# A change to a kernel

A Trainium2 kernel in raw Bass. Each change is traced through the code before it is run; then its result is given, and at the end why.

## The inputs

From the reference program:

~~~python
D_MODEL = 1024
BATCH = 1
SEQ = 512
DEPTH = 2
CHUNK = 64
MEM_LEN = 256
EPS = 1e-6
NEG_INF = -1e30
A_Q_HEADS = 8
A_KV_HEADS = 2
A_HEAD_DIM = 64
A_WINDOW = 128
A_WIN_CHUNKS = A_WINDOW // CHUNK
A_WIDTH = A_Q_HEADS * A_HEAD_DIM
B_HEADS = 4
B_KEY_DIM = 128
B_VAL_DIM = 128
B_WIDTH = B_HEADS * B_VAL_DIM
ROT_BASE = 10000.0
C_WIDTH = D_MODEL
C_CONV = 3
X_HEADS = 4
X_HEAD_DIM = D_MODEL // X_HEADS
EVEN_SPLITS = (A_WIDTH,
               A_KV_HEADS * A_HEAD_DIM,
               A_KV_HEADS * A_HEAD_DIM,
               A_WIDTH,
               B_HEADS * B_KEY_DIM,
               B_HEADS * B_KEY_DIM,
               B_WIDTH,
               B_WIDTH)
EVEN_IN = sum(EVEN_SPLITS)
EVEN_SPLIT_POINTS = tuple(int(p) for p in np.cumsum(EVEN_SPLITS)[:-1])
MIX_WIDTH = A_WIDTH + B_WIDTH
ODD_IN = 4 * C_WIDTH
N_EVEN = (DEPTH + 1) // 2
N_ODD = DEPTH // 2
DEPTH_2 = 1
POOL_WINDOWS = (2, 4, 8, 16)
POOL_GROUPS = 4
POOL_GROUP_DIM = D_MODEL // 8
MLA_HEADS = 8
def setup_inputs(seed=0):
    out = dict(first_inputs(seed))
    for name, value in second_inputs(seed + 1).items():
        if name != "x":
            out[name + "_2"] = value
    return out
def setup_inputs(seed=0):
    import zlib
    import numpy as np
    out = dict(_drawn_inputs(seed))
    spreads = {}
    factors = {'e_norm': 3.01,
     'e_sink': 64.0,
     'o_norm': 2.917,
     'o_conv_b': 3.846,
     'c_norm': 8.0,
     'c_mem_norm': 8.0,
     'gate_b_2': 6.28,
     'q_norm_g_2': 5.214,
     'kv_norm_g_2': 5.827,
     'mem_norm_g_2': 8.0,
     'b_router_group_2': 64.0,
     'b_router_expert_2': 31.384,
     'pool_scale_2': 8.0,
     'ffn_norm_g_2': 4.813}
    for name, (base, spread) in spreads.items():
        noise = np.random.default_rng([zlib.crc32(name.encode()), seed]).standard_normal(out[name].shape)
        drawn = base * np.exp(spread * noise) if base else spread * noise
        out[name] = __import__('jax').numpy.asarray(drawn.astype(out[name].dtype))
    for name, factor in factors.items():
        out[name] = (out[name] * factor).astype(out[name].dtype)
    return out
~~~

## The kernel

This version passes the check below. Parts that the changes do not touch are left out, as marked.

~~~python
from contextlib import ExitStack
import numpy as np
import concourse.bass as bass
from concourse import mybir
F32 = mybir.dt.float32
F32R = mybir.dt.float32r
I32 = mybir.dt.int32
ALU = mybir.AluOpType
ACT = mybir.ActivationFunctionType
AX = mybir.AxisListType
P = 128
T = 512
TT = T // P
D = 1024
KT = D // P
MEM = 256
MT = MEM // P
# ... lines 18 to 20 left out
RING = 3
BANKS = 4
# ... lines 23 to 53 left out
UNIT0, ACC0, RELEASE = {}, {}, []
# ... lines 55 to 71 left out
def build(nc, stream, x_in, mem_in, mem2_in, vectors, tables, decay, window, causal, pool_edge, positions, ident_in,
          router_w, router_b, iota_in, slot_in, before_in, w_gu, w_dn, out):
    ctx = ExitStack()
    with ctx:
        def sb(name, shape, dt=F32):
            return ctx.enter_context(nc.sbuf_tensor(name, shape, dt))
        def sem(name):
            return ctx.enter_context(nc.semaphore(name))
        w_ring = sb("w_ring", [P, RING, D])
        hi_ring = sb("hi_ring", [P, RING, D], F32R)
        lo_ring = sb("lo_ring", [P, RING, D], F32R)
        X = sb("X", [P, KT, T])
        xa_hi = sb("xa_hi", [P, KT, T], F32R)
        xa_lo = sb("xa_lo", [P, KT, T], F32R)
        yb_hi = sb("yb_hi", [P, KT, T], F32R)
        yb_lo = sb("yb_lo", [P, KT, T], F32R)
        cm_hi = sb("cm_hi", [P, 5 * T], F32R)
        cm_lo = sb("cm_lo", [P, 5 * T], F32R)
        U = sb("U", [P, KT, T])
        arena = sb("arena", [P, 11264])
        sumsq = sb("sumsq", [P, T])
        RB = sb("RB", [P, T])
        RBm = sb("RBm", [P, MEM])
        sq = sb("sq", [P, 2, T])
        ident = sb("ident", [P, P])
        ones = sb("ones", [P, P])
# ... lines 98 to 102 left out
        eps = sb("eps", [P, 1])
# ... lines 104 to 111 left out
        G = ps("G", [P, BANKS, T])
        S = ps("S", [P, 2, T])
        TR = ps("TR", [P, T])
        O = ps("O", [P, T])
        def V(name, j):
            return vec[:, VECTORS[name][0] + j:VECTORS[name][0] + j + 1]
        def A(lo, *shape):
            n = int(np.prod(shape))
            v = arena[:, lo:lo + n]
            if len(shape) == 2:
                v = v.rearrange("p (a b) -> p a b", a=shape[0])
            return v
# ... lines 124 to 127 left out
        landed = [sem(f"unit_landed{i}") for i in range(RING)]
# ... lines 129 to 137 left out
        col_full = sem("norm_cols")
        col_root = sem("norm_root")
        diag = sem("norm_diag")
        bc_full = sem("norm_bc")
        rb_ready = sem("norm_ready")
        gate_done = sem("gate_done")
        y_ready = sem("y_ready")
        y_high = sem("y_high")
        y_low = sem("y_low")
        s_full = sem("score_full")
        s_max = sem("score_max")
        s_exp = sem("score_exp")
        s_norm = sem("score_norm")
        t_full = sem("prob_t")
        pt_ready = sem("prob_t_ready")
        o_full = sem("o_full")
        o_free = sem("o_free")
        dve_order = sem("dve_order")
        sd_ready = sem("decayed_ready")
        sd_full = sem("decay_scores")
        rsq = sem("ret_square")
# ... lines 159 to 165 stand in the diff
        edge_land = sem("edge_landed")
        pos_land = sem("positions_landed")
        consts = sem("consts")
# ... lines 169 to 216 left out
        YB = {}
# ... lines 218 to 221 left out
        YL = {}
# ... lines 223 to 231 left out
        GB = {}
# ... lines 233 to 240 left out
        bv = A(4096, 4, T)
        swaP, swaPT = A(6144, 2, T), A(7168, 2, T)
        decayT = A(1024, 4, T)
        retSD = A(6144, 4, T)
        ret_root, ret_rinv = A(3072, T), A(3584, T)
        e_gs, e_y32, e_gl = A(8192, 2, T), A(9216, 2, T), A(10240, 2, T)
        bq, bk = U[:, 0:4, :], U[:, 4:8, :]
        Umem = U[:, 0:4, :].rearrange("p a (b c) -> p (a b) c", c=MEM)
        xk, xv = A(0, KT, MEM), A(2048, 2, D)
        xP, xPT = A(4096, 2, T), [A(5120, 4, T), A(7168, 4, T)]
# ... lines 251 to 259 left out
        mP, mPT = A(8064, 2, T), A(9088, 4, T)
        qn, kn = U[:, 0:4, :], U[:, 4:8, :]
        b_gl, b_gs, b_tmp = A(8064, 2, T), A(9088, 2, T), A(10112, T)
# ... lines 263 to 271 stand in the diff
        r_t = [A(512 + 128 * i, 4, 32) for i in range(8)]
        r_s = [A(1536 + 4 * i, 4) for i in range(16)]
        gu_w = [A(4096, KT, 512), A(0, KT, 512)]
# ... lines 275 to 277 left out
        before = A(10624, P)
# ... lines 279 to 284 left out
        sel_t = [yb_hi[:, 2 + i, :] for i in range(2)]
        ys_hi = yb_hi[:, 4:6, :]
        ys_lo = yb_hi[:, 6:8, :]
# ... lines 288 to 303 stand in the diff
                    sp.wait_ge(low, r * RING + (s + 1 - RING))
                    sp.dma_start(w_ring[:, s, :],
                                 stream[bass.ds(r * RING + s, 1)].rearrange("a p n -> (a p) n")
                                 ).then_inc(landed[s], 16)
            sp.wait_ge(evac, ACC0["g_mem"] + 16)
            sp.dma_start(gu_w[0], w_gu[0]).then_inc(ex_gu[0], 16)
            sp.dma_start(dn_w[0], w_dn[0]).then_inc(ex_dn[0], 16)
            sp.wait_ge(low, UNITS_PADDED)
            sp.dma_start(dn_w[1], w_dn[1]).then_inc(ex_dn[1], 16)
            sp.wait_ge(flag, 1)
            sp.dma_start(gu_w[1], w_gu[1]).then_inc(ex_gu[1], 16)
            def pair_loads(it, r):
                for e in range(2):
                    sp.wait_ge(gu_full, it * 2 + (e - 1))
                    sp.dma_start(gu_w[e], w_gu[bass.ds(r * 2 + e, 1)].rearrange("a p k n -> (a p) k n")
                                 ).then_inc(ex_gu[e], 16)
                sp.wait_ge(dn_full, it * 2)
# ... lines 321 to 329 left out
            for f in range(KT):
                sp.wait_ge(fin, f + 1)
                sp.dma_start(out[:, f, :], U[:, f, :]).then_inc(stored, 16)
            sp.wait_ge(stored, 16 * KT)
        @block.gpsimd
        def _(pool):
            nc.gpsimd.memset(ones[:, :], 1.0).then_inc(consts, 1)
            nc.gpsimd.memset(eps[:, :], EPS).then_inc(consts, 1)
            def lows(first, last):
                with pool.Fori(first // RING, last // RING) as r:
                    for s in range(RING):
                        pool.wait_ge(high, r * RING + (s + 1))
                        nc.gpsimd.tensor_tensor(lo_ring[:, s, :], w_ring[:, s, :], hi_ring[:, s, :],
                                                ALU.subtract).then_inc(low, 1)
            lows(0, UNITS_PADDED)
# ... lines 345 to 351 stand in the diff
                    m = state["high"]
                    act.wait_ge(landed[m % RING], 16 * (m // RING + 1))
                    if m >= RING:
                        kind, value = RELEASE[m - RING]
                        act.wait_ge(full if kind == "full" else used, value)
                    nc.scalar.activation(hi_ring[:, m % RING, :], w_ring[:, m % RING, :], ACT.Copy).then_inc(high, 1)
                    state["high"] += 1
            def unit_done(name, i):
                highs_through(UNIT0[name] + i + RING)
            def norm_tile(name, f, src, gain, dst, ready):
                i, base, sbase, n, w, split = NB[name]
                act.wait_ge(*ready)
                if base + f >= 2:
                    act.wait_ge(ssq, base + f - 1)
                if f == 0 and i > 0:
                    act.wait_ge(bc_full, i)
                nc.scalar.activation(sq[:, (base + f) % 2, 0:w], src, ACT.Square).then_inc(xsq, 1)
                if split:
                    nc.scalar.activation(dst, src, ACT.Identity, scale=gain).then_inc(xhi, 1)
            def norm_root(name, width):
                i, _, _, n, w, _ = NB[name]
                act.wait_ge(col_full, i + 1)
                nc.scalar.activation(root[:, 0:w // P], O[:, 0:w // P], ACT.Sqrt, bias=eps[:, :],
                                     scale=1.0 / width).then_inc(col_root, 1)
            def exps(u, heads, width, scale, probs, sink=False):
# ... lines 377 to 379 left out
                for h in range(heads):
                    i = nc.scalar.activation(probs[:, u % 2, h * width:(h + 1) * width],
                                             S[:, u % 2, h * width:(h + 1) * width], ACT.Exp,
                                             bias=nb[:, u % 2, h:h + 1], scale=scale,
# ... lines 384 to 386 left out
                i.then_inc(s_exp, 1)
# ... lines 388 to 393 left out
            def high_of(ready, src, dst):
                act.wait_ge(*ready)
                nc.scalar.activation(dst, src, ACT.Copy).then_inc(y_high, 1)
# ... lines 397 to 405 stand in the diff
                    unit_done(name, i)
            def swa_exp(u):
                t = u % TT
                exps(u, 2, P if t == 0 else 2 * P, 64 ** -0.5, swaP, sink=True)
            def swa_copy(u):
# ... lines 411 to 437 stand in the diff
                norm_root(name, D)
            def residual(stage, norm, gain, split=True):
# ... lines 440 to 445 left out
            def cross(i, norm):
                for name, k in ((f"k{i}", 8), (f"v{i}a", 4), (f"v{i}b", 4), (f"q{i}", 8)):
                    for j in range(k):
                        unit_done(name, j)
                        if name[0] == "k" and j == 0:
                            norm_root(norm, D)
                base = SU[f"x{i}"]
# ... lines 453 to 470 stand in the diff
            norm_root("o", D)
            for f in range(KT):
# ... lines 473 to 502 left out
            for half in range(2):
                for name, k in ((f"uv{half}", 1), (f"uk{half}", 1), (f"uq{half}", 3)):
                    for j in range(k):
                        unit_done(name, j)
# ... lines 507 to 525 stand in the diff
            unit_done("pool_w", 0)
            for g in range(4):
                high_of((evac, ACC0["pool_w"] + g + 1), p_y32[:, g % 2, :], yb_hi[:, 4 + g, :])
            def branch(stage, g0, bias):
                for f in range(0, KT, 2):
                    for e in range(2):
# ... lines 532 to 541 stand in the diff
            base = SU["x2"]
# ... lines 543 to 553 stand in the diff
                        high_of((o_full, OB["x2"] + j + 1), O[:, :], yb_hi[:, j, :])
            branch("g_mem", GB["mem"], "gate_b2")
# ... lines 556 to 565 left out
            for i in range(2 * TT):
                act.wait_ge(tm_full, i + 1)
                t, c = divmod(i, 2)
                nc.scalar.activation(tok_hi[:, t, c * T:(c + 1) * T], G[:, i % BANKS, :], ACT.Copy).then_inc(tm_hi, 1)
# ... lines 570 to 575 left out
            def take_tokens(it, b):
# ... lines 577 to 580 left out
                nc.scalar.activation(sel_t[b], TR[:, :], ACT.Copy).then_inc(st_ready, 1)
            def pair(it, b, more=True):
                act.wait_ge(gu_full, it * 2 + 2)
                nc.scalar.activation(silu_g, O[:, 0:2 * P], ACT.Silu).then_inc(eh_silu, 1)
                act.wait_ge(ws_ready, it + 1)
                for c in range(2):
                    act.wait_ge(dn_full, it * 2 + (c + 1))
                    nc.scalar.activation(ys_hi[:, c, :], G[:, 2 + c, :], ACT.Copy,
                                         scale=wslot[:, b:b + 1]).then_inc(ys_h, 1)
# ... lines 590 to 608 left out
        def _(dve):
            dve.wait_ge(consts, 2)
            dve.wait_ge(boot, 80)
# ... lines 612 to 617 left out
            def do(ins):
                note(ins)
                settle()
            def norm_tile(name, f, src, gain, hi, lo):
                i, base, sbase, n, w, split = NB[name]
                if split:
                    dve.wait_ge(xhi, sbase + f + 1)
                    nc.vector.scalar_tensor_tensor(lo, src, gain, hi, ALU.mult, ALU.subtract).then_inc(xlo, 1)
                dve.wait_ge(xsq, base + f + 1)
                if f == 0:
                    if i:
                        dve.wait_ge(col_full, i)
                    nc.vector.tensor_copy(sumsq[:, 0:w], sq[:, (base + f) % 2, 0:w]).then_inc(ssq, 1)
                else:
                    dve.wait_ge(ssq, base + f)
                    nc.vector.tensor_tensor(sumsq[:, 0:w], sumsq[:, 0:w], sq[:, (base + f) % 2, 0:w],
                                            ALU.add).then_inc(ssq, 1)
            def norm_cols(name, dst):
                i, _, _, n, w, _ = NB[name]
                dve.wait_ge(col_root, i + 1)
                do(nc.vector.reciprocal(dst[:, 0:w // P], root[:, 0:w // P]))
                for t in range(w // P):
                    ins = nc.vector.tensor_scalar(sq[:, 0, t * P:(t + 1) * P], ident[:, :], dst[:, t:t + 1], None,
                                                  ALU.mult)
                    if t < w // P - 1:
                        note(ins)
                ins.then_inc(diag, 1)
            def norm_bc(name, dst):
                i, _, _, n, w, _ = NB[name]
                dve.wait_ge(bc_full, i + 1)
                nc.vector.tensor_copy(dst[:, 0:w], TR[:, 0:w]).then_inc(rb_ready, 1)
                dve.wait_ge(rb_ready, i + 1)
# ... lines 650 to 654 left out
            def scaled(a, dst, by, w=T):
                take(a)
                nc.vector.tensor_tensor(dst, G[:, a % BANKS, 0:w], by, ALU.mult).then_inc(evac, 1)
            def by_token(a, dst, col):
                take(a)
                nc.vector.tensor_scalar(dst, G[:, a % BANKS, 0:T], col, None, ALU.mult).then_inc(evac, 1)
# ... lines 661 to 701 left out
            def normalise(u, heads, width, probs, sink=False):
                dve.wait_ge(s_exp, u + 1)
# ... lines 704 to 712 left out
                ins.then_inc(s_norm, 1)
            yl = {"high": 0, "low": 0}
            def low_of(src, hi, lo, signal):
# ... lines 716 to 722 stand in the diff
            norm_end("e", rc, RB)
            note(nc.vector.tensor_tensor(cosT, cosT, RB[:, :], ALU.mult))
# ... lines 725 to 731 left out
            nc.vector.tensor_tensor(ak[64:P, 1, :], G[64:P, a % BANKS, :], RB[64:P, :], ALU.mult).then_inc(evac, 1)
# ... lines 733 to 748 left out
            def swa_max(u):
                j, t = divmod(u, TT)
# ... lines 751 to 788 stand in the diff
                norm_end(name, rcm, RBm)
            def residual(stage, norm, gain):
                for f in range(KT):
                    a = ACC0[stage] + f
                    take(a)
                    nc.vector.tensor_tensor(X[:, f, :], X[:, f, :], G[:, a % BANKS, :], ALU.add).then_inc(evac, 1)
# ... lines 795 to 799 left out
            dve.wait_ge(mem_land[0], 16)
            mem_norm("m0", Umem, "m_norm0")
            residual("e_out", "c0", "c_norm0")
            def cross(i, norm):
# ... lines 804 to 810 left out
                for j in range(KT):
                    scaled(ACC0[f"q{i}"] + j, U[:, j, :], RB[:, :])
                base = SU[f"x{i}"]
# ... lines 814 to 825 stand in the diff
            do(nc.vector.memset(c_z[:, 0:2], 0.0))
            for f in range(KT):
# ... lines 828 to 839 left out
                dve.wait_ge(gate_done, g + 1)
                nc.vector.tensor_tensor(c_y32[:, f % 2, :], c_cv, c_gs[:, g % 2, :], ALU.mult).then_inc(y_ready, 1)
                low_of(c_y32[:, f % 2, :], yb_hi[:, f, :], yb_lo[:, f, :], y_low)
            dve.wait_ge(mem_land[1], 16)
# ... lines 844 to 896 left out
            for half in range(2):
                if half:
                    dve.wait_ge(o_full, 24 + 4)
# ... lines 900 to 905 left out
                for e in range(2):
                    a = ACC0[f"uq{half}"] + 4 + 2 * e
                    take(a + 1)
                    nc.vector.tensor_tensor(sq[:, 0, :], G[:, a % BANKS, :], cosq, ALU.mult).then_inc(evac, 1)
                    do(nc.vector.tensor_tensor(sq[:, 1, :], G[:, (a + 1) % BANKS, :], sinq, ALU.mult))
                    dve.wait_ge(evac, a + 1)
                    nc.vector.tensor_tensor(qrope[:, e, :], sq[:, 0, :], sq[:, 1, :], ALU.add).then_inc(evac, 1)
                    dve.wait_ge(evac, a + 2)
# ... lines 914 to 927 stand in the diff
                scaled(a, b_gl[:, g % 2, :], RB[:, :])
                dve.wait_ge(gate_done, g + 1)
# ... lines 930 to 935 stand in the diff
            settle()
            for g in range(4):
# ... lines 938 to 950 left out
                nc.vector.tensor_tensor(y[:, 0:16], y[:, 0:16], pu[:, 16:32], ALU.subtract).then_inc(y_ready, 1)
# ... lines 952 to 958 left out
            def branch(stage, g0, last=False):
                for f in range(0, KT, 2):
# ... lines 961 to 963 left out
                    for e in range(2):
                        dve.wait_ge(gate_done, g0 + f + e + 1)
# ... lines 966 to 970 left out
                        if last:
                            ins.then_inc(y_ready, 1)
                            dve.wait_ge(y_ready, YB["merged"] + f + e + 1)
# ... lines 974 to 981 stand in the diff
                by_token(ACC0["v2"] + m, v2t[:, m, :], rcm[:, m:m + 1])
            for j in range(4):
                scaled(ACC0["xq"] + j, q2[:, j, :], RB[:, :])
            base = SU["x2"]
# ... lines 986 to 995 stand in the diff
                        low_of(O[:, :], yb_hi[:, j, :], yb_lo[:, j, :], o_free)
            branch("g_mem", GB["mem"], last=True)
# ... lines 998 to 1067 left out
            def take_tokens(it, b):
                dve.wait_ge(ws_full, it + 1)
                nc.vector.tensor_copy(wslot[0:SLOTS, b:b + 1], O[0:SLOTS, 0:1]).then_inc(ws_half, 1)
# ... lines 1071 to 1124 left out
        def _(pe):
            pe.wait_ge(consts, 2)
            pe.wait_ge(boot, 80)
            def mm(*args, **kw):
                return nc.tensor.matmul(*args, **kw)
# ... lines 1130 to 1135 left out
            def bank_free(a):
                if a >= BANKS:
                    pe.wait_ge(evac, a - BANKS + 1)
            def unit_ready(n):
                pe.wait_ge(low, n + 1)
            def tile(name, i, hi, lo, w=T, acc=None, k0=0, k=KT, part=0, ready=None):
                n = UNIT0[name] + i
                a = ACC0[name] + i if acc is None else acc
                unit_ready(n)
                bank_free(a)
                for kk in range(k):
                    if ready:
                        pe.wait_ge(*ready(kk))
                    b = part * k + kk
                    ins = three(G[:, a % BANKS, 0:w], n, slice(b * P, (b + 1) * P), hi[:, k0 + kk, 0:w],
                                lo[:, k0 + kk, 0:w], kk == 0, kk == k - 1)
                ins.then_inc(full, 1)
# ... lines 1153 to 1170 left out
            def norm_cols(name):
                i, base, _, n, w, _ = NB[name]
                pe.wait_ge(ssq, base + n)
                for t in range(w // P):
                    ins = mm(O[:, t:t + 1], sumsq[:, t * P:(t + 1) * P], ones[:, 0:1], start=True, stop=True)
                ins.then_inc(col_full, 1)
            def norm_bc(name):
                i, _, _, _, w, _ = NB[name]
                pe.wait_ge(diag, i + 1)
                mm(TR[:, 0:w], ones[:, :], sq[:, 0, 0:w], start=True, stop=True).then_inc(bc_full, 1)
            def norm(name):
                norm_cols(name)
                norm_bc(name)
# ... lines 1184 to 1186 left out
            def transposed(u, probs, blocks):
                pe.wait_ge(s_norm, u + 1)
# ... lines 1189 to 1194 left out
            def scores_free(u):
                if u >= 2:
                    pe.wait_ge(s_exp, u - 1)
# ... lines 1198 to 1218 left out
            def swa_scores(u):
                j, t = divmod(u, TT)
                scores_free(u)
                k0 = max(0, t - 1) * P
                w = P if t == 0 else 2 * P
                for h in range(2):
                    ins = mm(S[:, u % 2, h * w:(h + 1) * w], aq[:, j, t * P:(t + 1) * P], ak[:, h, k0:k0 + w],
                             start=True, stop=True)
                ins.then_inc(s_full, 1)
            def swa_values(u):
                j, t = divmod(u, TT)
                pe.wait_ge(pt_ready, u + 1)
                if t == 0 and j:
                    pe.wait_ge(y_ready, j)
# ... lines 1233 to 1237 left out
                                 swaPT[:, u % 2, b * P:(b + 1) * P], start=b == 0, stop=b == 2 * len(kts) - 1)
                if t == TT - 1:
                    ins.then_inc(o_full, 1)
# ... lines 1241 to 1282 stand in the diff
                    if j == 0:
                        norm_cols(norm_name)
                    if j == 1:
# ... lines 1286 to 1293 left out
                ob = {0: 8, 1: 16}[i]
                def scores(u):
                    hp, t = divmod(u, TT)
                    scores_free(base + u)
                    for h in range(2):
                        for d in range(2):
                            j = 2 * (2 * hp + h) + d
# ... lines 1301 to 1324 stand in the diff
            norm_cols("o")
            tile("conv", 1, xa_hi, xa_lo)
# ... lines 1327 to 1334 stand in the diff
            tile("qd", 0, xa_hi, xa_lo, ready=low_ready("mix"))
            norm_cols("mix")
            tile("qd", 1, xa_hi, xa_lo)
# ... lines 1338 to 1347 left out
            for half in range(2):
# ... lines 1349 to 1365 left out
                pe.wait_ge(evac, ACC0[f"uq{half}"] + 8)
                def scores(u):
                    h, t = divmod(u, TT)
                    hh = h % 4
                    q, w = slice(t * P, (t + 1) * P), P * (t + 1)
                    scores_free(base + u)
                    s = S[:, (base + u) % 2, 0:w]
# ... lines 1373 to 1382 stand in the diff
                        if h:
                            pe.wait_ge(o_free, 16 + h)
                        for kt in range(TT):
                            ins = mm(O[:, kt * P:T], vh[:, kt, (h % 4) * P:(h % 4 + 1) * P], mPT[:, kt, kt * P:T],
                                     start=kt == 0, stop=kt == TT - 1)
                        ins.then_inc(o_full, 1)
            for f in range(KT):
                tile("br_mla", 2 * f, xa_hi, xa_lo)
                tile("br_mla", 2 * f + 1, yb_hi, yb_lo,
# ... lines 1392 to 1397 stand in the diff
            def branch(stage, k0, ready):
                for f in range(0, KT, 2):
                    a = ACC0[stage] + 2 * f
                    for e in range(2):
                        tile(stage, f // 2 * 3 + e, xa_hi, xa_lo, acc=a + e)
# ... lines 1403 to 1409 stand in the diff
            for j in range(4):
                tile("xq", j, xa_hi, xa_lo)
            pe.wait_ge(evac, ACC0["xq"] + 4)
            pe.wait_ge(rb_ready, NB["m2"][0] + 1)
            base = SU["x2"]
            def scores2(u):
                hp, t = divmod(u, TT)
                scores_free(base + u)
                for h in range(2):
                    j = 2 * hp + h
                    ins = mm(S[:, (base + u) % 2, h * MEM:(h + 1) * MEM], q2[:, j, t * P:(t + 1) * P],
# ... lines 1421 to 1430 stand in the diff
                    for h in range(2):
                        j = 2 * hp + h
                        if j:
                            pe.wait_ge(o_free, 24 + j)
# ... lines 1435 to 1437 left out
                        ins.then_inc(o_full, 1)
# ... lines 1439 to 1448 left out
            for i in range(2 * TT):
                t, c = divmod(i, 2)
                if i >= BANKS:
                    pe.wait_ge(tm_lo, i - BANKS + 1)
# ... lines 1453 to 1537 left out
def lay_out_stream(i):
# ... lines 1539 to 1541 left out
    aq, ak, av, ag, bq, bk, bv, bg = split(i["e_w_in"][0], (512, 128, 128, 512, 512, 512, 512, 512))
# ... lines 1543 to 1566 left out
    for half in range(2):
# ... lines 1568 to 1632 left out
def kernel(**inputs):
# ... lines 1634 to 1658 left out
    args = [nc.dram_tensor(f"in_{k}_dram", v.shape, mybir.dt.from_np(v.dtype), kind="ExternalInput").ap() for k, v in arrays.items()]
# ... lines 1660 to 1668 left out
~~~

## The check

Each version is built for the chip and then run in the instruction-level simulator with its race detector on. The run must end, and the outputs must be finite and agree with the reference within bounds. A version can fail by a data race, a semaphore race, a deadlock, NaN or inf, wrong values, a read of memory that it has not written, or a refusal by the build. The simulator fills memory that was never written with NaN and refuses most reads of bytes that still belong to an earlier tile.

## Change 1, to the kernel above

~~~diff
--- before.py
+++ after.py
@@ -159,7 +159,7 @@
         rsum = sem("ret_sum")
         rroot = sem("ret_root")
         boot = sem("boot_loads")
-        x_land = sem("x_landed")
+        x_land = [sem(f"x_landed{f}") for f in range(KT)]
         mem_land = [sem(f"mem_landed{i}") for i in range(3)]
         decay_land = sem("decay_landed")
         mla_land = sem("mla_tables_landed")
@@ -263,9 +263,9 @@
         pu, pa, pb_ = A(0, T + 16), A(528, T + 16), A(1056, T + 16)
         edge = A(1600, 4, 16)
         p_y32 = A(1664, 2, T)
-        m2raw, q2 = A(0, KT, MEM), A(0, 4, T)
-        k2t, v2t = A(2048, 4, MEM), A(3072, 2, T)
-        P2, PT2 = A(4096, 2, T), [A(5120, 4, T), A(5120, 4, T)]
+        m2raw, q2 = A(2816, KT, MEM), A(2816, 4, T)
+        k2t, v2t = A(0, 4, MEM), A(1024, 2, T)
+        P2, PT2 = A(4864, 2, T), [A(5888, 4, T), A(5888, 4, T)]
         rw = A(0, KT, 36)
         r_b, r_iota = A(288, 36), A(324, 32)
         r_lg = A(356, 4, 36)
@@ -288,16 +288,24 @@
         xg = U[:, 0:2, :].rearrange("p a (b c) -> p (a b) c", c=P)
         hid = U[:, 2, :].rearrange("p (j e s) -> p j e s", j=2, e=2)
         silu_g = RB[:, 0:2 * P]
+        def ret_o(h):
+            return O[:, :] if h % 2 == 0 else TR[:, :]
+        def ret_sums(h):
+            return G[:, (ACC0["e_bg"] + h + 2) % BANKS, :]
+        def x_o(j):
+            return O[:, :] if j < 4 or j % 2 == 0 else TR[:, :]
         block = ctx.enter_context(nc.Block())
         @block.sync
         def _(sp):
             sp.dma_start(vec[:, :], vectors).then_inc(boot, 16)
+            sp.dma_start(w_ring[:, 0, :], stream[0]).then_inc(landed[0], 16)
+            for f in range(KT):
+                sp.dma_start(X[:, f, :], x_in[:, f, :]).then_inc(x_land[f], 16)
             sp.dma_start(ident[:, :], ident_in).then_inc(boot, 16)
-            sp.dma_start(X[:, :, :], x_in).then_inc(x_land, 16)
             sp.dma_start(cosT, tables[0]).then_inc(boot, 16)
             sp.dma_start(sinT, tables[1]).then_inc(boot, 16)
             sp.dma_start(RBm[:, :], window).then_inc(boot, 16)
-            for n in range(RING):
+            for n in range(1, RING):
                 sp.dma_start(w_ring[:, n, :], stream[n]).then_inc(landed[n], 16)
             with sp.Fori(1, UNITS_PADDED // RING) as r:
                 for s in range(RING):
@@ -345,7 +353,6 @@
         @block.scalar
         def _(act):
             act.wait_ge(consts, 2)
-            act.wait_ge(boot, 80)
             state = {"high": 0}
             def highs_through(n):
                 while state["high"] <= min(n, UNITS_PADDED - 1):
@@ -397,9 +404,11 @@
             def gate(acc, g, logits, result, func, bias=0.0):
                 act.wait_ge(evac, acc + 1)
                 nc.scalar.activation(result[:, g % 2, :], logits[:, g % 2, :], func, bias=bias).then_inc(gate_done, 1)
+            act.wait_ge(boot, 80)
             for f in range(KT):
-                norm_tile("e", f, X[:, f, :], V("e_norm", f), xa_hi[:, f, :], (x_land, 16))
-            highs_through(RING - 1)
+                norm_tile("e", f, X[:, f, :], V("e_norm", f), xa_hi[:, f, :], (x_land[f], 16))
+                if f % 3 == 0:
+                    highs_through(f // 3)
             norm_root("e", D)
             for name, k in (("e_aq", 4), ("e_ak", 1), ("e_bq", 4), ("e_bk", 4), ("e_av", 1), ("e_bv", 4)):
                 for i in range(k):
@@ -411,27 +420,38 @@
                 w = 256 if u % TT == 0 else 512
                 copy_t(u, swaPT[:, u % 2, 0:w], w)
             swa_exp(0)
+            swa_exp(1)
             for u in range(16):
-                if u + 1 < 16:
-                    swa_exp(u + 1)
+                j, t = divmod(u, TT)
+                if t == 0 and j:
+                    high_of((y_ready, YB["swa"] + j), e_y32[:, (j - 1) % 2, :], yb_hi[:, j - 1, :])
+                swa_copy(u)
+                if u + 2 < 16:
+                    swa_exp(u + 2)
                 if u == 14:
                     act.dma_start(decayT, decay).then_inc(decay_land, 16)
-                swa_copy(u)
-                if u % TT == TT - 1:
-                    j = u // TT
+                if t == 0:
                     unit_done("e_ag", j)
                     gate(ACC0["e_ag"] + j, GB["ag"] + j, e_gl, e_gs, ACT.Silu)
-                    high_of((y_ready, YB["swa"] + j + 1), e_y32[:, j % 2, :], yb_hi[:, j, :])
+            high_of((y_ready, YB["swa"] + 4), e_y32[:, 1, :], yb_hi[:, 3, :])
+            def ret_finish(h):
+                act.wait_ge(rsum, h + 1)
+                nc.scalar.activation(ret_root, ret_sums(h), ACT.Sqrt, bias=eps[:, :], scale=1.0 / P).then_inc(rroot, 1)
+            def ret_high(h):
+                high_of((y_ready, YB["ret"] + h + 1), e_y32[:, h % 2, :], yb_hi[:, 4 + h, :])
             for h in range(4):
+                unit_done("e_bg", h)
+                gate(ACC0["e_bg"] + h, GB["bg"] + h, e_gl, e_gs, ACT.Silu)
+                if h:
+                    ret_finish(h - 1)
                 act.wait_ge(o_full, 4 + h + 1)
                 if h == 3:
                     act.dma_start(Umem, mem_in).then_inc(mem_land[0], 16)
-                nc.scalar.activation(sq[:, 0, :], O[:, :], ACT.Square).then_inc(rsq, 1)
-                unit_done("e_bg", h)
-                gate(ACC0["e_bg"] + h, GB["bg"] + h, e_gl, e_gs, ACT.Silu)
-                act.wait_ge(rsum, h + 1)
-                nc.scalar.activation(ret_root, TR[:, :], ACT.Sqrt, bias=eps[:, :], scale=1.0 / P).then_inc(rroot, 1)
-                high_of((y_ready, YB["ret"] + h + 1), e_y32[:, h % 2, :], yb_hi[:, 4 + h, :])
+                nc.scalar.activation(sq[:, 0, :], ret_o(h), ACT.Square).then_inc(rsq, 1)
+                if h:
+                    ret_high(h - 1)
+            ret_finish(3)
+            ret_high(3)
             def mem_norm(name, raw, landed_sem, gain):
                 for f in range(KT):
                     norm_tile(name, f, raw[:, f, :], V(gain, f), mem_hi[:, f, :], (landed_sem, 16))
@@ -453,18 +473,17 @@
                 def one(u):
                     exps(base + u, 2, MEM, 256 ** -0.5, xP)
                 one(0)
+                one(1)
                 for u in range(8):
-                    if u + 1 < 8:
-                        one(u + 1)
                     hp, t = divmod(u, TT)
                     copy_t(base + u, xPT[hp][:, :, t * P:(t + 1) * P], T, True)
-                    if u == 7:
-                        pass
-                for j in range(KT):
-                    high_of((o_full, OB[f"x{i}"] + j + 1), OBANK(j), yb_hi[:, j, :])
+                    if u + 2 < 8:
+                        one(u + 2)
+                    if u >= 4:
+                        high_of((o_full, OB[f"x{i}"] + u - 3), x_o(u - 4), yb_hi[:, u - 4, :])
+                for j in range(4, KT):
+                    high_of((o_full, OB[f"x{i}"] + j + 1), x_o(j), yb_hi[:, j, :])
             OB = {"x0": 8, "x1": 16, "mla": 24, "x2": 32}
-            def OBANK(j):
-                return O[:, :]
             cross(0, "c0")
             act.dma_start(Umem, mem_in).then_inc(mem_land[1], 16)
             residual("o0", "o", "o_norm")
@@ -507,19 +526,22 @@
                 def one(u):
                     exps(base + u, 1, P * (u % TT + 1), 192 ** -0.5, mP)
                 one(16 * half)
+                one(16 * half + 1)
                 for u in range(16 * half, 16 * half + 16):
-                    if u + 1 < 16 * half + 16:
-                        one(u + 1)
                     t = u % TT
                     copy_t(base + u, mPT[:, 0:t + 1, t * P:(t + 1) * P], P * (t + 1), True)
+                    if u + 2 < 16 * half + 16:
+                        one(u + 2)
                     if t == TT - 1:
                         j = u // TT
                         high_of((o_full, OB["mla"] + j + 1), O[:, :], yb_hi[:, j, :])
             act.dma_start(edge, pool_edge).then_inc(edge_land, 16)
+            act.dma_start(m2raw, mem2_in).then_inc(mem_land[2], 16)
             for f in range(KT):
                 unit_done("br_mla", 2 * f)
                 gate(ACC0["br_mla"] + 2 * f, GB["mla"] + f, b_gl, b_gs, ACT.Sigmoid, V("gate_b1", f))
                 unit_done("br_mla", 2 * f + 1)
+            mem_norm("m2", m2raw, mem_land[2], "m2_norm")
             for g in range(4):
                 unit_done("pool", g)
                 high_of((y_ready, YB["pooled"] + g + 1), p_y32[:, g % 2, :], yb_hi[:, g, :])
@@ -532,10 +554,7 @@
                         unit_done(stage, f // 2 * 3 + e)
                         gate(ACC0[stage] + 2 * f + e, g0 + f + e, b_gl, b_gs, ACT.Sigmoid, V(bias, f + e))
                     unit_done(stage, f // 2 * 3 + 2)
-            act.wait_ge(y_low, YL["y_pool"] + 4)
-            act.dma_start(m2raw, mem2_in).then_inc(mem_land[2], 16)
             branch("g_pool", GB["pool"], "gate_b0")
-            mem_norm("m2", m2raw, mem_land[2], "m2_norm")
             for name in ("k2", "v2", "xq"):
                 for j in range(4):
                     unit_done(name, j)
@@ -543,11 +562,12 @@
             def one2(u):
                 exps(base + u, 2, MEM, P ** -0.5, P2)
             one2(0)
+            one2(1)
             for u in range(8):
-                if u + 1 < 8:
-                    one2(u + 1)
                 hp, t = divmod(u, TT)
                 copy_t(base + u, PT2[0][:, :, t * P:(t + 1) * P], T, True)
+                if u + 2 < 8:
+                    one2(u + 2)
                 if t == TT - 1:
                     for e in range(2):
                         j = 2 * hp + e
@@ -716,7 +736,6 @@
                 yl["high"] += 1
                 dve.wait_ge(y_high, yl["high"])
                 nc.vector.tensor_tensor(lo, src, hi, ALU.subtract).then_inc(signal, 1)
-            dve.wait_ge(x_land, 16)
             swa_m = RBm
             for f in range(KT):
                 norm_tile("e", f, X[:, f, :], V("e_norm", f), xa_hi[:, f, :], xa_lo[:, f, :])
@@ -751,38 +770,54 @@
                 sink = vec[:, VECTORS["sink"][0] + 2 * j:VECTORS["sink"][0] + 2 * j + 2]
                 w = P if t == 0 else 2 * P
                 maxima(u, 2, w, 64 ** -0.5, swa_m[:, 256 - w:256], 0, sink)
+            def swa_low(j):
+                low_of(e_y32[:, j % 2, :], yb_hi[:, j, :], yb_lo[:, j, :], y_low)
             swa_max(0)
+            swa_max(1)
             for u in range(16):
-                if u + 1 < 16:
-                    swa_max(u + 1)
                 j, t = divmod(u, TT)
                 normalise(u, 2, P if t == 0 else 2 * P, swaP, sink=True)
+                if u + 2 < 16:
+                    swa_max(u + 2)
+                g = GB["ag"] + j
+                if t == 0:
+                    scaled(ACC0["e_ag"] + j, e_gl[:, g % 2, :], RB[:, :])
+                    if j:
+                        swa_low(j - 1)
                 if t == TT - 1:
-                    g = GB["ag"] + j
-                    scaled(ACC0["e_ag"] + j, e_gl[:, g % 2, :], RB[:, :])
                     dve.wait_ge(gate_done, g + 1)
                     dve.wait_ge(o_full, j + 1)
                     nc.vector.tensor_tensor(e_y32[:, j % 2, :], O[:, :], e_gs[:, g % 2, :],
                                             ALU.mult).then_inc(y_ready, 1)
-                    low_of(e_y32[:, j % 2, :], yb_hi[:, j, :], yb_lo[:, j, :], y_low)
+            swa_low(3)
             dve.wait_ge(decay_land, 16)
+            def ret_y(h):
+                g = GB["bg"] + h
+                dve.wait_ge(rroot, h + 1)
+                do(nc.vector.reciprocal(ret_rinv, ret_root))
+                do(nc.vector.tensor_tensor(e_y32[:, h % 2, :], ret_o(h), ret_rinv, ALU.mult))
+                dve.wait_ge(gate_done, g + 1)
+                nc.vector.tensor_tensor(e_y32[:, h % 2, :], e_y32[:, h % 2, :], e_gs[:, g % 2, :],
+                                        ALU.mult).then_inc(y_ready, 1)
+            def ret_low(h):
+                low_of(e_y32[:, h % 2, :], yb_hi[:, 4 + h, :], yb_lo[:, 4 + h, :], y_low)
             n = 0
             for h in range(4):
+                g = GB["bg"] + h
+                scaled(ACC0["e_bg"] + h, e_gl[:, g % 2, :], RB[:, :])
                 for jt in range(TT):
                     w = T - jt * P
                     dve.wait_ge(sd_full, n + 1)
                     nc.vector.tensor_tensor(retSD[:, n % 4, 0:w], S[:, n % 2, 0:w], decayT[:, h, 0:w],
                                             ALU.mult).then_inc(sd_ready, 1)
                     n += 1
-                g = GB["bg"] + h
-                scaled(ACC0["e_bg"] + h, e_gl[:, g % 2, :], RB[:, :])
-                dve.wait_ge(rroot, h + 1)
-                do(nc.vector.reciprocal(ret_rinv, ret_root))
-                do(nc.vector.tensor_tensor(e_y32[:, h % 2, :], O[:, :], ret_rinv, ALU.mult))
-                dve.wait_ge(gate_done, g + 1)
-                nc.vector.tensor_tensor(e_y32[:, h % 2, :], e_y32[:, h % 2, :], e_gs[:, g % 2, :],
-                                        ALU.mult).then_inc(y_ready, 1)
-                low_of(e_y32[:, h % 2, :], yb_hi[:, 4 + h, :], yb_lo[:, 4 + h, :], y_low)
+                if h > 1:
+                    ret_low(h - 2)
+                if h:
+                    ret_y(h - 1)
+            ret_low(2)
+            ret_y(3)
+            ret_low(3)
             def mem_norm(name, raw, gain):
                 for f in range(KT):
                     norm_tile(name, f, raw[:, f, :], V(gain, f), mem_hi[:, f, :], mem_lo[:, f, :])
@@ -814,12 +849,15 @@
                 def top(u):
                     maxima(base + u, 2, MEM, 256 ** -0.5)
                 top(0)
+                top(1)
                 for u in range(8):
-                    if u + 1 < 8:
-                        top(u + 1)
                     normalise(base + u, 2, MEM, xP)
-                for j in range(KT):
-                    low_of(O[:, :], yb_hi[:, j, :], yb_lo[:, j, :], o_free)
+                    if u + 2 < 8:
+                        top(u + 2)
+                    if u >= 5:
+                        low_of(x_o(u - 5), yb_hi[:, u - 5, :], yb_lo[:, u - 5, :], o_free)
+                for j in range(3, KT):
+                    low_of(x_o(j), yb_hi[:, j, :], yb_lo[:, j, :], o_free)
             cross(0, "c0")
             residual("o0", "o", "o_norm")
             norm_end("o", rc, RB)
@@ -914,14 +952,17 @@
                 def top(u):
                     t = u % TT
                     maxima(base + u, 1, P * (t + 1), 192 ** -0.5, maskc, P * t)
+                def mla_low(j):
+                    low_of(O[:, :], yb_hi[:, j, :], yb_lo[:, j, :], o_free)
                 top(16 * half)
+                top(16 * half + 1)
                 for u in range(16 * half, 16 * half + 16):
-                    if u + 1 < 16 * half + 16:
-                        top(u + 1)
                     normalise(base + u, 1, P * (u % TT + 1), mP)
-                    if u % TT == TT - 1:
-                        j = u // TT
-                        low_of(O[:, :], yb_hi[:, j, :], yb_lo[:, j, :], o_free)
+                    if u + 2 < 16 * half + 16:
+                        top(u + 2)
+                    if u % TT == 1 and u > 16 * half + 1:
+                        mla_low(u // TT - 1)
+                mla_low(4 * half + 3)
             for f in range(KT):
                 g = GB["mla"] + f
                 a = ACC0["br_mla"] + 2 * f
@@ -930,6 +971,8 @@
                 take(a + 1)
                 nc.vector.tensor_tensor(U[:, f, :], G[:, (a + 1) % BANKS, :], b_gs[:, g % 2, :],
                                         ALU.mult).then_inc(evac, 1)
+            dve.wait_ge(mem_land[2], 16)
+            mem_norm("m2", m2raw, "m2_norm")
             dve.wait_ge(edge_land, 16)
             for z in (pu, pa, pb_):
                 note(nc.vector.memset(z[:, 0:16], 0.0))
@@ -974,8 +1017,6 @@
                         else:
                             do(ins)
             branch("g_pool", GB["pool"])
-            dve.wait_ge(mem_land[2], 16)
-            mem_norm("m2", m2raw, "m2_norm")
             for j in range(4):
                 scaled(ACC0["k2"] + j, k2t[:, j, :], RBm[:, :], MEM)
             for m in range(MT):
@@ -986,10 +1027,11 @@
             def top2(u):
                 maxima(base + u, 2, MEM, P ** -0.5)
             top2(0)
+            top2(1)
             for u in range(8):
-                if u + 1 < 8:
-                    top2(u + 1)
                 normalise(base + u, 2, MEM, P2)
+                if u + 2 < 8:
+                    top2(u + 2)
                 if u % TT == TT - 1:
                     for e in range(2):
                         j = u // TT * 2 + e
@@ -1241,42 +1283,55 @@
             pe.wait_ge(evac, ACC0["e_bv"] + 4)
             pe.wait_ge(rb_ready, 1)
             swa_scores(0)
+            swa_scores(1)
             for u in range(16):
-                if u + 1 < 16:
-                    swa_scores(u + 1)
+                if u % TT == 0:
+                    tile("e_ag", u // TT, xa_hi, xa_lo)
                 transposed(u, swaP, 2 if u % TT == 0 else 4)
+                if u + 2 < 16:
+                    swa_scores(u + 2)
                 swa_values(u)
-                if u % TT == TT - 1:
-                    tile("e_ag", u // TT, xa_hi, xa_lo)
-            pe.wait_ge(s_norm, 16)
-            n = 0
+            def ret_scores(m):
+                h, jt = divmod(m, TT)
+                w = T - jt * P
+                if m >= 2:
+                    pe.wait_ge(sd_ready, m - 1)
+                mm(S[:, m % 2, 0:w], bk[:, h, jt * P:(jt + 1) * P], bq[:, h, jt * P:T], start=True,
+                   stop=True).then_inc(sd_full, 1)
+            def ret_sum(h):
+                bank_free(ACC0["e_bg"] + h + 2)
+                pe.wait_ge(rsq, h + 1)
+                mm(ret_sums(h), ones[:, :], sq[:, 0, :], start=True, stop=True).then_inc(rsum, 1)
+            pe.wait_ge(s_exp, 16)
+            ret_scores(0)
+            ret_scores(1)
             for h in range(4):
-                def ret_scores(m, jt):
-                    w = T - jt * P
-                    if m >= 2:
-                        pe.wait_ge(sd_ready, m - 1)
-                    mm(S[:, m % 2, 0:w], bk[:, h, jt * P:(jt + 1) * P], bq[:, h, jt * P:T], start=True,
-                       stop=True).then_inc(sd_full, 1)
-                ret_scores(4 * h, 0)
-                if h == 0:
-                    pe.wait_ge(y_ready, 4)
-                else:
-                    pe.wait_ge(y_ready, 4 + h)
+                if h > 1:
+                    pe.wait_ge(rroot, h - 1)
+                tile("e_bg", h, xa_hi, xa_lo)
+                if h:
+                    ret_sum(h - 1)
+                pe.wait_ge(y_ready, (4, 4, 5, 6)[h])
                 for jt in range(TT):
-                    if jt + 1 < TT:
-                        ret_scores(4 * h + jt + 1, jt + 1)
-                    pe.wait_ge(sd_ready, 4 * h + jt + 1)
-                    ins = mm(O[:, jt * P:T], bv[:, jt, h * P:(h + 1) * P], retSD[:, (4 * h + jt) % 4, 0:T - jt * P],
+                    m = 4 * h + jt
+                    pe.wait_ge(sd_ready, m + 1)
+                    ins = mm(ret_o(h)[:, jt * P:T], bv[:, jt, h * P:(h + 1) * P], retSD[:, m % 4, 0:T - jt * P],
                              start=jt == 0, stop=jt == TT - 1)
-                ins.then_inc(o_full, 1)
-                tile("e_bg", h, xa_hi, xa_lo)
-                pe.wait_ge(rsq, h + 1)
-                mm(TR[:, :], ones[:, :], sq[:, 0, :], start=True, stop=True).then_inc(rsum, 1)
-            norm("m0")
-            def project(stage, hi, lo, base=None, sems=None):
+                    if jt == TT - 1:
+                        ins.then_inc(o_full, 1)
+                    if m + 2 < 16:
+                        ret_scores(m + 2)
+            ret_sum(3)
+            def project(stage, hi, lo, base=None, sems=None, beside=None):
                 for f in range(KT):
+                    if stage == "e_out" and f in (0, 1):
+                        pe.wait_ge(rroot, f + 3)
                     tile(stage, f, hi, lo, ready=(lambda kk: (sems, base + kk + 1)) if f == 0 else None)
-            project("e_out", yb_hi, yb_lo, YL["swa"], y_low)
+                    if beside and f == 2:
+                        norm_cols(beside)
+                    if beside and f == 3:
+                        norm_bc(beside)
+            project("e_out", yb_hi, yb_lo, YL["swa"], y_low, beside="m0")
             def cross(i, norm_name):
                 for j in range(KT):
                     tile(f"k{i}", j, mem_hi, mem_lo, MEM)
@@ -1301,24 +1356,25 @@
                             ins = mm(S[:, (base + u) % 2, h * MEM:(h + 1) * MEM], U[:, j, t * P:(t + 1) * P],
                                      xk[:, j, :], start=d == 0, stop=d == 1)
                     ins.then_inc(s_full, 1)
-                def values(hp):
+                def values(j):
+                    hp, h = divmod(j // 2, 2)
                     pe.wait_ge(pt_ready, base + 4 * hp + 4)
-                    for h in range(2):
-                        for d in range(2):
-                            j = 2 * (2 * hp + h) + d
-                            if j:
-                                pe.wait_ge(o_free, ob - 8 + j)
-                            for m in range(MT):
-                                ins = mm(O[:, :], xv[:, m, j * P:(j + 1) * P], xPT[hp][:, 2 * h + m, :],
-                                         start=m == 0, stop=m == MT - 1)
-                            ins.then_inc(o_full, 1)
+                    if j:
+                        pe.wait_ge(o_free, ob - 8 + (j if j < 5 else j - 1))
+                    for m in range(MT):
+                        ins = mm(x_o(j), xv[:, m, j * P:(j + 1) * P], xPT[hp][:, 2 * h + m, :],
+                                 start=m == 0, stop=m == MT - 1)
+                    ins.then_inc(o_full, 1)
                 scores(0)
+                scores(1)
                 for u in range(8):
-                    if u + 1 < 8:
-                        scores(u + 1)
                     transposed(base + u, xP, 4)
-                values(0)
-                values(1)
+                    if u + 2 < 8:
+                        scores(u + 2)
+                    if u >= 4:
+                        values(u - 4)
+                for j in range(4, KT):
+                    values(j)
             cross(0, "c0")
             project("o0", yb_hi, yb_lo, 0, o_free)
             tile("conv", 0, xa_hi, xa_lo, ready=low_ready("o"))
@@ -1327,8 +1383,7 @@
             norm_bc("o")
             for i in range(2, 32):
                 tile("conv", i, xa_hi, xa_lo)
-            norm("m1")
-            project("o_out", yb_hi, yb_lo, YL["conv"], y_low)
+            project("o_out", yb_hi, yb_lo, YL["conv"], y_low, beside="m1")
             cross(1, "c1")
             project("o1", yb_hi, yb_lo, 8, o_free)
             norm("f1")
@@ -1373,10 +1428,11 @@
                     mm(s, qn[:, hh, q], kn[:, hh, 0:w], start=True, stop=False)
                     mm(s, qrope[:, hh // 2, q], krope[:, hh % 2, 0:w], start=False, stop=True).then_inc(s_full, 1)
                 scores(16 * half)
+                scores(16 * half + 1)
                 for u in range(16 * half, 16 * half + 16):
-                    if u + 1 < 16 * half + 16:
-                        scores(u + 1)
                     transposed(base + u, mP, u % TT + 1)
+                    if u + 2 < 16 * half + 16:
+                        scores(u + 2)
                     if u % TT == TT - 1:
                         h = u // TT
                         pe.wait_ge(pt_ready, base + u + 1)
@@ -1392,6 +1448,7 @@
                      ready=(lambda kk: (o_free, 16 + kk + 1)) if f == 0 else None)
             for g in range(4):
                 tile("pool", g, xa_hi, xa_lo)
+            norm("m2")
             for g in range(4):
                 tile("pool_w", 0, yb_hi, yb_lo, acc=ACC0["pool_w"] + g, k0=g, k=1, part=g,
                      ready=lambda kk: (y_low, YL["pooled"] + g + 1))
@@ -1403,7 +1460,6 @@
                     for e in range(2):
                         tile(stage, f // 2 * 3 + 2, yb_hi, yb_lo, acc=a + 2 + e, k0=k0, k=4, part=e, ready=ready)
             branch("g_pool", 4, lambda kk: (y_low, YL["y_pool"] + kk + 1))
-            norm("m2")
             for j in range(4):
                 tile("k2", j, mem_hi, mem_lo, MEM)
             wide("v2", 4, MT, mem_hi, mem_lo)
@@ -1421,10 +1477,11 @@
                              k2t[:, j, :], start=True, stop=True)
                 ins.then_inc(s_full, 1)
             scores2(0)
+            scores2(1)
             for u in range(8):
-                if u + 1 < 8:
-                    scores2(u + 1)
                 transposed(base + u, P2, 4)
+                if u + 2 < 8:
+                    scores2(u + 2)
                 hp, t = divmod(u, TT)
                 if t == TT - 1:
                     pe.wait_ge(pt_ready, base + u + 1)
~~~

### Trace

1. Hunks in order.
 - `x_land` becomes eight semaphores.
 - `m2raw`, `q2`, `k2t`, `v2t`, `P2`, `PT2` move in `arena`.
 - `ret_o`, `ret_sums`, `x_o` name PSUM places (O, TR, G banks).
 - SP: `landed[0]` and eight X loads come early.
 - ACT: `boot` wait moves; highs are interleaved in norm "e"; the swa, ret, cross, mla and x2 loops look two ahead; `m2raw` load and `mem_norm("m2")` move to just after `br_mla`.
 - DVE: the `x_land` wait goes; same loops; `mem_norm("m2")` moves before the pool stage.
 - PE: same loops; `norm("m0")` and `norm("m1")` go inside `project`; `norm("m2")` goes between `pool` and `pool_w`.

2. Start. Does DVE read X unordered now? ACT waits `(x_land[f], 16)`, then increments `xhi`; DVE waits `xhi` ≥ sbase+f+1 before reading `X[:, f, :]`. Ordered. `boot` still receives five loads, 80. Unit 0 is loaded once, since the loop is now `range(1, RING)`. `highs_through(f // 3)` at f=0,3,6 gives units 0,1,2, none needing a release. Closed.

3. Arena, in fp32 columns: `k2t` 0–1024, `v2t` 1024–2048, `m2raw`/`q2` 2816–4864, `P2` 4864–5888, `PT2` 5888–7936. Pool scratch ends at 1664+1024=2688 and `b_gl` starts at 8064, so `m2raw` touches neither. The DMA into it follows ACT's `high_of` on `o_full` ≥ 24+8, so the MLA matmuls have finished. `q2` overwrites `m2raw` only after DVE has finished norm m2. `gu_w[0]` (4096–8192) waits for `evac` ≥ g_mem+16, after x2. No overlap hazard appears in the printed lines.

4. Swa loop. Does `swa_exp(u + 2)` overwrite `swaP[u%2]` while PE transposes u? ACT first does `swa_copy(u)`, which consumes the transposed result. `swa_max(u + 2)` reuses the slot of u after `normalise(u)` waited for `s_exp` u+1. `swa_scores(u + 2)` waits for `s_exp` ≥ u+1. At u=4, values waits for `y_ready` ≥ 1, made by DVE at u=3 after `o_full` 1, and PE issued values(3) earlier. At u=15 nothing is looked ahead. The decay load at u=14 comes after exp(15), issued at u=13 behind its wait for `s_max` ≥ 16, so score matmul 15 has finished reading `aq` by then. Closed.

5. Retention. The bank of `ret_sums(h)` is e_bg+h+2 mod 4. For h=2 that is e_bg+0, which `e_out` 0 reuses, taking e_out to follow e_bg; the wait is `rroot` ≥ 3, so root 2 is done. `e_out` 1 waits for 4. `e_bg` 2 shares with sum 0 and waits for `rroot` ≥ 1; `e_bg` 3 waits for 2. O at h=2 needs `ret_y(0)`: `y_ready` ≥ 5. TR at h=3 needs `ret_y(1)`: ≥ 6. `sq[:, 0]` for head h is rewritten after `ret_finish(h - 1)` waited for `rsum` ≥ h. `retSD[m%4]` is rewritten after `sd_full` m+1, and that score is queued behind the value matmul m−2; the Trainium skill says matmuls complete in program order. Closed.

6. Could retention stall? PE h=1: tile e_bg 1, then `ret_sum(0)` needs `rsq` 1. ACT h=0 gives it after the gate (DVE evacuates e_bg 0 first) and `o_full` 5. DVE h=1 does its four products before `ret_y(0)`, which needs `rroot` 1 from ACT h=1. Everything advances; h=2 and h=3 repeat it.

7. Norm m0 inside `e_out`. ACT runs `mem_norm`, whose `norm_root` waits for `col_full`, before any `unit_done("e_out", ...)`. Which highs exist then? `unit_done("e_bg", 3)` runs `highs_through(UNIT0 + 3 + RING)`, and `while state["high"] <= ...` is inclusive, so the three units after e_bg 3: e_out 0, 1, 2. PE calls `norm_cols(beside)` after f=2, so it needs only these three. Tile 3 needs a later high, which ACT can issue once the root is done, provided the left-out lines of `residual` call `unit_done` first. The four unevacuated tiles fit in BANKS=4. m1 beside `o_out` has the same shape.

8. Cross. values(j) on O for j≤4 waits for j lows. j=5 goes to TR after `pt_ready` base+8. j=6 waits for 5, so the low of 4 has read O; j=7 waits for 6, so the low of 5 has read TR. At u=5, values(1) needs low(0), which DVE does after `top(7)`, whose score PE issued earlier in that trip. At u=7, values(3) needs low(2), issued by DVE in u=7. Closed.

9. MLA and x2. `mla_low` runs at u=5,9,13, then j=3; in half 1 at u=21,25,29, then j=7. PE at u=7 waits for `o_free` ≥ 17, supplied at u=5. `mPT` is overwritten by copy(4) only after ACT's `high_of` for `o_full` of head 0. In x2 the score u+2 is issued before values, so neither ACT's `one2` nor DVE's `top2` starves. Closed.

10. Norm m2, tested as in step 7. PE order:
 - sixteen `br_mla` tiles
 - `for g in range(4): tile("pool", g, xa_hi, xa_lo)`
 - `norm("m2")`

 ACT order:
 - last `unit_done("br_mla", 2 * f + 1)`, index 15
 - `mem_norm("m2", ...)`
 - `unit_done("pool", g)`

 Does the high for pool 3 exist before ACT stops in the norm? `unit_done("br_mla", 15)` issues highs through UNIT0[br_mla]+18. The ring is consumed in stream order, so pool is units +16 to +19, one per g. The highs cover pool 0, 1, 2; pool 3 is +19 and its high is issued by `unit_done("pool", 0)`.

11. Follow the stop. ACT's eight norm tiles need only `mem_land[2]` and `ssq` from DVE, which DVE supplies after its br_mla work. Then `norm_root` executes `act.wait_ge(col_full, i + 1)`. The only increment of that value is PE's `norm_cols("m2")`, after pool 3. PE's tile pool 3 executes `unit_ready(n)`, `low` ≥ n+1. GpSimd raises that only after `high` ≥ n+1, and `high` rises only on ACT, which is waiting. DVE is in `norm_cols` waiting for `col_root`, also from ACT.

12. Could something else issue that high? `mem_norm` as printed is norm tiles followed by `norm_root`; `gate` and `norm_tile` hold no `highs_through`. Banks are no help: four pool tiles fit, but the ring holds three units. In the old order ACT passed every pool and `g_pool` unit before norm m2, and PE reached `norm("m2")` right after `g_pool`, so no cycle existed.

13. Weighing. The reused buffers and PSUM places close on printed waits. The cycle ACT → `col_full` → PE pool 3 → `low` → `high` → ACT is independent of timing and is met on every schedule. The stream order is inferred from the order of consumption, and the m0 placement after exactly three tiles agrees with it. The forecast is a deadlock at norm m2, after the `pool` tiles 0 to 2.

Verdict before the run: it deadlocks (chance of passing: 4 in 100).

### Result

The version deadlocked.

~~~text
DeadlockException: Deadlock detected!
simulate(): machine quiescent with 11 timeline(s) still parked — deadlock:
  Core 0: PL waits for ACT, ACT waits for PE, PE waits for PL.
  The program has branches, so an instruction said to be still to come may never run.
  Core 0: PL is stuck at I-232 (TensorTensor, kernel.py:350): unit_high (Sem103) is 174 and must be >= 175. ACT I-1619 (Activation, kernel.py:364) would add 1, but comes 2 instructions after I-1616, where ACT is stuck; 47 more instructions would add to it.
  Core 0: ACT is stuck at I-1616 (Activation, kernel.py:381): norm_cols (Sem112) is 10 and must be >= 11. PE I-10861 (Matmult, kernel.py:1171) would add 1, but comes 26 instructions after I-10834, where PE is stuck; 2 more instructions would add to it.
  Core 0: PE is stuck at I-10834 (EventSemaphore, just before kernel.py:1171): unit_low (Sem104) is 174 and must be >= 175. PL I-232 (TensorTensor, kernel.py:350) adds 1 on each pass of its loop, and PL is stuck in that loop at I-232; 2 more inst
~~~

## Trying a fix

Steps 10 and 11 found this fault. ACT at I-1616 waits for norm_cols 11; PE at I-10834 and PL at I-232 both stand at 174 of 175, pool 3's unit. As `beside` does, the repair counts columns after three tiles, needing no further high.

~~~diff
--- before.py
+++ after.py
@@ -1449,5 +1449,7 @@
             for g in range(4):
                 tile("pool", g, xa_hi, xa_lo)
-            norm("m2")
+                if g == 2:
+                    norm_cols("m2")
+            norm_bc("m2")
             for g in range(4):
                 tile("pool_w", 0, yb_hi, yb_lo, acc=ACC0["pool_w"] + g, k0=g, k=1, part=g,
~~~

Highs for pool 0 to 2 exist before ACT enters norm m2, so `col_full` reaches 11. ACT takes its root, then issues pool 3's high, while DVE prepares `diag` for `norm_bc`. Counts and banks stay unchanged. The remaining risk is behind the deadlock: x2's reordered loop, the moved arena views and left-out buffer views have not yet run to the end. Chance of passing: 86 in 100.

The patched version passed the check.

The run confirms that the cycle at norm m2 is gone and that the version runs to the end with outputs within bounds; the patched version was not run on a chip. The patch cures the fault: PE raises `col_full` before pool tile 3 asks for its high. It gives up no part of the change and adds no wait. The moved `arena` views and the x2 loop passed, but no run tested either alone.

## Why change 1 failed

The deciding rule comes from the code: `RING = 3` lets `highs_through` run only three units past the last `unit_done`, so PE must raise `col_full` within those units. Before the change, ACT had passed every `g_pool` unit when it stopped for this norm. The same semaphores would hang a chip: the Trainium skill's page on debugging hangs names an unsatisfiable set of waits as a usual cause (not run).

The trace in hindsight. The forecast was right, and steps 10 and 11 decided it.

Step 11's claim that ACT's norm tiles "need only" `mem_land[2]` and `ssq` is too strong: at f = 0 `norm_tile` also runs `act.wait_ge(bc_full, i)`, which the earlier norms had met, since ACT got past it to `norm_root`. Step 1 misplaces the `m2raw` load: `act.dma_start(m2raw, mem2_in)` stands before ACT's `br_mla` loop, and only `mem_norm("m2", ...)` comes after it. Step 1 also counts ret among the ACT loops that look two ahead, but there ACT finishes each head one trip late. Neither slip bears on the cycle. Step 13's inferred stream order is supported by the message and by the run of the patched version. Step 7 rested partly on the left-out lines of `residual`; the patched version keeps that m0 and m1 placement and runs to the end, which settles the doubt for the simulator. The trace named no second fault, and the run showed none.

To carry over. When a reduction or norm is moved between weight tiles on one engine, count the units that the feeding engine has already issued before it blocks on that norm. The norm's producer must sit no later than just after the last of those units, here the third.
